# A change to a kernel

A Trainium2 kernel in Tile for eight cores. Each change is traced through the code before it is run; then its result is given, and at the end why.

## The inputs

From the reference program:

~~~python
D_MODEL = 1024
BATCH = 1
SEQ = 512
DEPTH = 2
H_ATTN = 8
D_ATTN = 64
ATTN_QK = H_ATTN * 2 * D_ATTN
ATTN_V = H_ATTN * 2 * D_ATTN
Q_BLOCK = 128
N_BUCKETS = 32
MAX_DISTANCE = 128
H_MLSTM = 4
DK_MLSTM = 128
DV_MLSTM = 256
MLSTM_QK = H_MLSTM * DK_MLSTM
MLSTM_V = H_MLSTM * DV_MLSTM
N_MLSTM_GATES = 4
CONV_WIDTH = 3
MLSTM_CHUNK = 64
D_FF = ((8 * D_MODEL // 3 + 255) // 256) * 256
EPS = 1e-6
SPLIT_SIZES = (ATTN_QK, ATTN_QK, ATTN_V, MLSTM_QK, MLSTM_QK, MLSTM_V, MLSTM_V,
               N_MLSTM_GATES * H_MLSTM, D_MODEL, D_MODEL)
D_IN = 2 * ATTN_QK + ATTN_V + 2 * MLSTM_QK + 2 * MLSTM_V + N_MLSTM_GATES * H_MLSTM + 2 * D_MODEL
kernel_name = 'hybrid_diffattn_mlstm_encoder'
_drawn_inputs = setup_float32
def setup_float32(seed: int = 0) -> dict:
    key = jax.random.key(0)
    ks = jax.random.split(key, 24)
    nrm = jax.random.normal
    D = D_MODEL
    def gain(k, n):
        return 1.0 + 0.05 * nrm(k, (DEPTH, n), jnp.float32)
    ib = 0.1 * nrm(ks[13], (DEPTH, 2, H_MLSTM), jnp.float32)
    fb = jnp.linspace(3.0, 6.0, H_MLSTM, dtype=jnp.float32) + 0.1 * nrm(ks[14], (DEPTH, 2, H_MLSTM), jnp.float32)
    return {
        'x': nrm(ks[0], (BATCH, SEQ, D), jnp.float32),
        'rel_bias': 0.5 * nrm(ks[1], (N_BUCKETS, H_ATTN), jnp.float32),
        'ln_mix_pre': gain(ks[2], D),
        'ln_mix_post': gain(ks[3], D),
        'ln_ffn_pre': gain(ks[4], D),
        'ln_ffn_post': gain(ks[5], D),
        'w_in': nrm(ks[6], (DEPTH, D, D_IN), jnp.float32) * D ** -0.5,
        'lambda_q1': 0.1 * nrm(ks[7], (DEPTH, D_ATTN), jnp.float32),
        'lambda_k1': 0.1 * nrm(ks[8], (DEPTH, D_ATTN), jnp.float32),
        'lambda_q2': 0.1 * nrm(ks[9], (DEPTH, D_ATTN), jnp.float32),
        'lambda_k2': 0.1 * nrm(ks[10], (DEPTH, D_ATTN), jnp.float32),
        'attn_subln': gain(ks[11], 2 * D_ATTN),
        'mlstm_conv': nrm(ks[12], (DEPTH, CONV_WIDTH, 2 * MLSTM_QK), jnp.float32) * CONV_WIDTH ** -0.5,
        'mlstm_gate_bias': jnp.concatenate([ib, fb], axis=1),
        'mlstm_norm': gain(ks[15], MLSTM_V),
        'w_branch_attn': nrm(ks[16], (DEPTH, ATTN_V, D), jnp.float32) * ATTN_V ** -0.5,
        'w_branch_mlstm': nrm(ks[17], (DEPTH, MLSTM_V, D), jnp.float32) * MLSTM_V ** -0.5,
        'w_out': nrm(ks[18], (DEPTH, D, D), jnp.float32) * D ** -0.5,
        'w_gate_up': nrm(ks[19], (DEPTH, D, 2 * D_FF), jnp.float32) * D ** -0.5,
        'w_down': nrm(ks[20], (DEPTH, D_FF, D), jnp.float32) * D_FF ** -0.5,
    }
def setup_float32(seed=0):
    import zlib
    import numpy as np
    out = dict(_drawn_inputs(seed))
    spreads = {}
    factors = {'lambda_q2': 3.392}
    for name, (base, spread) in spreads.items():
        noise = np.random.default_rng([zlib.crc32(name.encode()), seed]).standard_normal(out[name].shape)
        drawn = base * np.exp(spread * noise) if base else spread * noise
        out[name] = __import__('jax').numpy.asarray(drawn.astype(out[name].dtype))
    for name, factor in factors.items():
        out[name] = (out[name] * factor).astype(out[name].dtype)
    return out
def setup_inputs():
    return {k: jnp.asarray(v).astype(jnp.bfloat16) for k, v in setup_float32(0).items()}
~~~

## The kernel

This version passes the check below. Parts that the changes do not touch are left out, as marked.

~~~python
import math
from contextlib import nullcontext
import numpy as np
import ml_dtypes
import concourse.bass as bass
from concourse import mybir
BF = mybir.dt.bfloat16
F32 = mybir.dt.float32
I32 = mybir.dt.int32
ALU = mybir.AluOpType
ACT = mybir.ActivationFunctionType
CORES = ("core_a", "core_b", "hbm")
GROUPS = [list(range(8))]
DEPTH = 2
NH = 2
HT = 256
TOK = 32
EPS = 1e-6
def input_shard_spec():
    return {
        "rel_bias": (None, CORES),
        "w_branch_attn": (None, None, CORES),
        "w_branch_mlstm": (None, None, CORES),
        "w_out": (None, CORES, None),
        "w_down": (None, CORES, None),
        "mlstm_norm": (None, CORES),
        "mlstm_gate_bias": (None, None, ("core_a", "core_b")),
    }
def _bucket_onehot():
    rel = np.arange(1024) - 511
    n = np.abs(rel)
    thr = np.array([1, 2, 3, 4, 5, 6, 7, 8, 12, 16, 23, 32, 46, 64, 91])
    b = np.searchsorted(thr, n, side="right") + np.where(rel > 0, 16, 0)
    oh = np.zeros((32, 1024), np.float32)
    oh[b, np.arange(1024)] = 8.0
    return oh
def kernel(tc, ins, outs):
# ... lines 38 to 58 left out
    brow_d = nc.dram_tensor("brow_scratch", [1, 1024], BF)
    ET = mybir.EngineType
# ... lines 61 to 69 left out
    ):
        xr = ap_.tile([64, 1024], BF, name="xr")
        for hf in range(NH):
            nc.sync.dma_start(out=xr[hf * 32 : hf * 32 + 32, :], in_=ins["x"][0, bass.ds(pid_s * TOK + hf * HT, TOK), :])
        LN = ("ln_mix_pre", "ln_mix_post", "ln_ffn_pre", "ln_ffn_post")
        vec0_r = cp.tile([16, 128], BF, name="vec0_r")
        vecs_r = cp.tile([64, 128], BF, name="vecs_r")
        cbf = cp.tile([128, 4, 128], BF, name="cbf")
        nc.scalar.dma_start(out=cbf[:], in_=c_bf[:, :, :])
        nc.scalar.dma_start(out=vec0_r[:], in_=ins[LN[0]][:, :].rearrange("l (k p) -> (l k) p", p=128))
        IDB = cbf[:, 0, :]
        JB = cbf[:, 1, :]
        maskt = cbf[:, 2:4, :]
        def win(l, c0, idx=None):
            idx = pid_s if idx is None else idx
            return ins["w_in"][l, :, bass.ds(idx * 128 + c0, 128)].rearrange("(k p) c -> p k c", p=128)
        def alloc_in(l):
            w = {}
            for nm in ("aq", "ak", "mq", "mk"):
                w[nm] = wp.tile([128, 8, 128], BF, name=f"w_{nm}{l}", tag=f"w_{nm}")
            w["tok"] = wp.tile([128, 8, 388], BF, name=f"w_tok{l}", tag="w_tok")
            w["g16"] = wp.tile([128, 8, 16], BF, name=f"w_g16{l}", tag="w_g16")
            return w
        def load_tok(l, w):
            q = nc.sync
            q.dma_start(out=w["g16"][:], in_=ins["w_in"][l, :, 6144:6160].rearrange("(k p) c -> p k c", p=128))
            q.dma_start(out=w["tok"][:, :, 0:128], in_=win(l, 2048))
            q.dma_start(out=w["tok"][:, :, 128:256], in_=win(l, 4096))
            q.dma_start(out=w["tok"][:, :, 256:384], in_=win(l, 5120))
        def fix_gates(w):
            nc.vector.tensor_copy(
                w["tok"][:, :, 384:388].unsqueeze(3),
                w["g16"][:].rearrange("p k (g h) -> p k g h", h=4)[:, :, :, bass.ds(hd_v, 1)],
            )
        def load_qk(l, w, names):
            src = {"aq": win(l, 0), "ak": win(l, 1024), "mq": win(l, 3072, hd), "mk": win(l, 3584, hd)}
            for nm in names:
                nc.sync.dma_start(out=w[nm][:], in_=src[nm])
        def alloc_mix(l, w):
            for nm in ("ga", "gm", "bra", "brm"):
                w[nm] = wp.tile([128, 8, 128], BF, name=f"w_{nm}{l}", tag=f"w_{nm}")
            w["out"] = wp.tile([128, 1024], BF, name=f"w_out{l}", tag="w_out")
        def load_mix(l, w, names):
            src = {
                "ga": win(l, 6160), "gm": win(l, 7184),
                "bra": ins["w_branch_attn"][l].rearrange("(k p) c -> p k c", p=128),
                "brm": ins["w_branch_mlstm"][l].rearrange("(k p) c -> p k c", p=128),
                "out": ins["w_out"][l],
            }
            for nm in names:
                nc.sync.dma_start(out=w[nm][:], in_=src[nm])
        def alloc_ffn(l, w):
            w["gu"] = wp.tile([128, 8, 704], BF, name=f"w_gu{l}", tag="w_gu")
            w["dn"] = wp.tile([128, 3, 1024], BF, name=f"w_dn{l}", tag="w_dn")
        def load_ffn(l, w):
            q = nc.sync
            q.dma_start(out=w["gu"][:, :, 0:352], in_=ins["w_gate_up"][l, :, bass.ds(pid_s * 352, 352)].rearrange("(k p) c -> p k c", p=128))
            q.dma_start(out=w["gu"][:, :, 352:704], in_=ins["w_gate_up"][l, :, bass.ds(pid_s * 352 + 2816, 352)].rearrange("(k p) c -> p k c", p=128))
            q.dma_start(out=w["dn"][:, 0:2, :], in_=ins["w_down"][l, 0:256, :].rearrange("(k p) c -> p k c", p=128))
            q.dma_start(out=w["dn"][0:96, 2, :], in_=ins["w_down"][l, 256:352, :])
        def holds(w, names, src):
            for nm in names:
                if nm == "out":
                    spots = [w[nm][0:1, 0:1]]
                else:
                    at = {"tok": (0, 128, 256), "gu": (0, 352)}.get(nm, (0,))
                    spots = [w[nm][0:1, 0, c : c + 1] for c in at]
                    if nm == "dn":
                        spots.append(w[nm][0:1, 2, 0:1])
                for spot in spots:
                    nc.gpsimd.tensor_copy(spot, src)
        W = [alloc_in(0), alloc_in(1) if False else None]
        load_tok(0, W[0])
        for n_, nm in enumerate(LN[1:]):
            nc.scalar.dma_start(out=vecs_r[n_ * 16 : n_ * 16 + 16, :], in_=ins[nm][:, :].rearrange("l (k p) -> (l k) p", p=128))
# ... lines 145 to 149 left out
        gbr = cp.tile([1, DEPTH * 4], BF, name="gbr")
        nc.scalar.dma_start(out=gbr[:], in_=ins["mlstm_gate_bias"][:, :, :].rearrange("l g o -> o (l g)"))
        rb = cp.tile([32, 1], BF, name="rb")
        nc.scalar.dma_start(out=rb[:], in_=ins["rel_bias"][:, :])
        onehot = cp.tile([32, 1024], BF, name="onehot")
        nc.scalar.dma_start(out=onehot[:], in_=c_oh[:, :])
        cf = cp.tile([128, 4, 128], F32, name="cf")
        ident = cf[:, 0, :]
        ones_f = cf[:, 3, :]
        lamr = cp.tile([1, 4, DEPTH * 64], BF, name="lamr")
        for n_, nm in enumerate(("lambda_q1", "lambda_k1", "lambda_q2", "lambda_k2")):
            nc.scalar.dma_start(out=lamr[:, n_, :], in_=ins[nm][:, :].rearrange("(o l) d -> o (l d)", o=1))
        ones_b = cp.tile([128, 128], BF, name="ones_b")
        nc.vector.memset(ones_b[:], 1.0)
        mean_b = cp.tile([128, 128], BF, name="mean_b")
        nc.vector.memset(mean_b[:], 1.0 / 1024)
        one = cp.tile([128, 1], F32, name="one")
        nc.vector.memset(one[:], 1.0)
        onesr = cp.tile([1, 128], F32, name="onesr")
        nc.vector.memset(onesr[:], 1.0)
        epsr = cp.tile([1, TOK], F32, name="epsr")
        nc.vector.memset(epsr[:], EPS)
        xT = [ap_.tile([128, 8, TOK], F32, name=f"xT{hf}") for hf in range(NH)]
        vec0 = cp.tile([128, 16], F32, name="vec0")
        vecs = cp.tile([128, 64], F32, name="vecs")
        def gvec(nm, l):
            n_ = LN.index(nm)
            return vec0[:, l * 8 : l * 8 + 8] if n_ == 0 else vecs[:, (2 * n_ - 2 + l) * 8 : (2 * n_ - 2 + l) * 8 + 8]
        def rsqrt_of(dst, m, n, tag):
            P = dst.shape[0]
            y = wk.tile([P, n], F32, name=f"rs_y{tag}")
            t = wk.tile([P, n], F32, name=f"rs_t{tag}")
            nc.vector.tensor_scalar(y[:].bitcast(I32), m.bitcast(I32), -0.5, float(0x5F370000), op0=ALU.mult, op1=ALU.add)
            nc.vector.scalar_tensor_tensor(t[:], y[:], 0.6155076480504195, y[:], op0=ALU.mult, op1=ALU.mult)
            nc.vector.tensor_tensor(t[:], t[:], m, op=ALU.mult)
            nc.vector.scalar_tensor_tensor(t[:], t[:], -2.0450783982827136, t[:], op0=ALU.add, op1=ALU.mult)
            nc.vector.scalar_tensor_tensor(dst, t[:], 1.8799081414701022, y[:], op0=ALU.add, op1=ALU.mult)
        def rsqrt(dst, src, scale, n, tag):
            m = wk.tile([dst.shape[0], n], F32, name=f"rs_m{tag}")
            nc.vector.tensor_scalar(m[:], src, scale, EPS, op0=ALU.mult, op1=ALU.add)
            rsqrt_of(dst, m[:], n, tag)
        def bc_t(ap2):
            return ap2.unsqueeze(2).to_broadcast([128, 8, TOK])
        def bc_k(ap2):
            return ap2.unsqueeze(1).to_broadcast([128, 8, TOK])
        def normed(src3, g, dst, hook=None):
            sq = wk.tile([128, 8, TOK], BF, name="nsq")
            nc.vector.tensor_tensor(sq[:], src3, src3, op=ALU.mult)
            ps = pav.tile([128, TOK], F32, name="av")
# ... lines 199 to 201 left out
            t = wk.tile([128, 8, TOK], F32, name="pn")
# ... lines 203 to 205 left out
            r = wk.tile([128, TOK], F32, name="nr")
            rsqrt_of(r[:], ps[:], TOK, "n")
            nc.vector.tensor_tensor(dst, t[:], bc_k(r[:]), op=ALU.mult)
        def post_norm(yT, hf, g, padded=None):
            t = wk.tile([128, 8, TOK], F32, name="pn2")
            normed(yT[:], g, t[:])
            if padded is None:
                nc.vector.tensor_tensor(xT[hf][:], xT[hf][:], t[:], op=ALU.add)
            else:
                z = padded[:]
                dst = bass.AP(tensor=z.tensor, offset=z.offset, ap=[list(z.ap[0]), [257, 4], [128, 2], [4, TOK]])
                x4, t4 = (v[:].rearrange("p (q c) t -> p q c t", c=2) for v in (xT[hf], t))
                nc.vector.tensor_tensor(dst, x4, t4, op=ALU.add)
        def pre_norm(hf, g, hook=None):
            ho = wk.tile([128, TOK, 8], BF, name="hown")
            normed(xT[hf][:], g, ho[:].rearrange("p t k -> p k t"), hook)
            return ho
        def gather_start(*pairs, stream=None):
            with tc.collective(replica_groups=GROUPS, shared_outs=[d for d, _ in pairs], sems=len(pairs), stream=stream) as cc:
                waits = []
                for (d, x), recv in zip(pairs, cc.sems):
                    inc = cc.remote_dma_broadcast_einops(d, x, remote_sem=recv, repeat="R p f -> S p R f")
                    waits.append((cc, recv, inc, d))
            def wait():
                for cc, recv, inc, d in waits:
                    cc.wait_inc(recv, inc, acquire=[d])
            return wait
        class Exchange:
            def __init__(self, outs_, stream):
                self.block = tc.collective(replica_groups=GROUPS, shared_outs=outs_, sems=len(outs_), stream=stream)
                self.cc = self.block.__enter__()
                self.sems = iter(self.cc.sems)
            def gather(self, dst, src):
                recv = next(self.sems)
                inc = self.cc.remote_dma_broadcast_einops(dst, src, remote_sem=recv, repeat="R p f -> S p R f")
                return lambda: self.cc.wait_inc(recv, inc, acquire=[dst])
            def gather_h(self, t, ho):
                return self.gather(t[:].rearrange("p r t k -> p r (t k)"), ho[:].rearrange("p t k -> p (t k)"))
            def close(self):
                self.block.__exit__(None, None, None)
        def rs_start(hf):
            dst, src = yT[hf][:], part[hf][:]
            with tc.collective(
                replica_groups=GROUPS, shared_outs=[dst], shared_ins=[src], sems=1, stream=f"rs{hf}"
            ) as cc:
                (recv,) = cc.sems
                inc = cc.remote_dma_broadcast_einops(
                    dst, src.rearrange("p m (s t) -> p m s t", s=8), remote_sem=recv,
                    reduce="R p m S t -> S p m t", op=ALU.add,
                )
            return lambda: cc.wait_inc(recv, inc, acquire=[dst], acquire_for_writing=[src])
        def flat2(t):
            return t[:].rearrange("p r t k -> p r (t k)")
        def gather_h(t, ho):
            return gather_start((flat2(t), ho[:].rearrange("p t k -> p (t k)")))
        def h_tile(name, hf):
            return ap_.tile([128, 8, TOK, 8], BF, name=f"{name}{hf}", tag=f"{name}{hf}")
        def warm(n, pool=pav, name="av"):
            ps = pool.tile([128, 512], F32, name=name)
            for _ in range(n):
                nc.tensor.matmul(ps[:], IDB, tbias[:, 0:512], start=True, stop=True)
        def flat(t):
            return t[:].rearrange("p r t k -> p (r t) k")
        alloc_mix(0, W[0])
        alloc_ffn(0, W[0])
        with tc.manual_schedule(**ordered):
            v0ps = psc.tile([128, 16], BF, name="s")
            xtp = psc.tile([128, 8, 64], BF, name="s")
# ... lines 274 to 280 left out
            start = Exchange([t[:].rearrange("p r t k -> p r (t k)") for t in cur], None)
            wait0 = start.gather_h(cur[0], ho)
            nc.vector.tensor_copy(xT[1][:], xtp[:, :, 32:64])
            ho = pre_norm(1, gvec("ln_mix_pre", 0))
            wait1 = start.gather_h(cur[1], ho)
            start.close()
            wait0()
# ... lines 288 to 295 left out
            vps = psc.tile([128, 64], BF, name="s")
# ... lines 297 to 299 left out
        for hf in range(NH):
            t = cp.tile([128, 8, 128], BF, name=f"xz{hf}")
            nc.gpsimd.memset(t[:], 0.0)
            xz.append(t)
        zi = cp.tile([128, 4, 33], F32, name="zi")
        nc.vector.memset(zi[:], 0.0)
        ex = cp.tile([128, 2, 4], F32, name="ex")
        nc.vector.memset(ex[:], 0.0)
        M = cp.tile([33, 512], BF, name="M")
        nc.vector.memset(M[:], 0.0)
        vM = cp.tile([128, 4, 129], BF, name="vM")
        nc.vector.memset(vM[:, :, 128:129], 1.0)
        raws = []
        for nm in ("mqp", "mkp"):
            t = cp.tile([128, 514], BF, name=nm)
# ... lines 315 to 317 left out
        def inproj(l):
            w = W[l]
            a = dict(
                qT=ap_.tile([128, 512], BF, name="qT"), kT=ap_.tile([128, 512], BF, name="kT"),
                vA=ap_.tile([128, 4, 128], BF, name="vA"), sgo=ap_.tile([128, 4, 132], F32, name="sgo"),
                G=ap_.tile([128, 4, 4], F32, name="G"),
                tga=ap_.tile([128, 512], BF, name="tga"), tgm=ap_.tile([128, 512], BF, name="tgm"),
            )
            def copy(on_act, dst, src):
                if on_act:
                    nc.scalar.activation(dst, src, ACT.Copy)
                else:
                    nc.vector.tensor_copy(dst, src)
            def proj_steps(nm, hf, ps):
                def step(k):
                    return lambda: nc.tensor.matmul(
                        ps, w[nm][:, k, :], flat(cur[hf])[:, :, k], start=(k == 0), stop=(k == 7)
                    )
                return [step(k) for k in range(8)]
            def projT(nm, hf):
                ps = pp.tile([128, HT], F32, name="pp")[:]
                for step in proj_steps(nm, hf, ps):
                    step()
                return ps
            def tok_steps(b, ps):
                hf, b2 = divmod(b, 2)
                def step(k):
                    def go():
                        lhs = flat(cur[hf])[:, b2 * 128 : b2 * 128 + 128, k]
                        nc.tensor.matmul(ps, lhs, w["tok"][:, k, 0 : ps.shape[1]], start=(k == 0), stop=(k == 7))
                        if k == 0 and hf == 0:
                            nc.tensor.matmul(
                                ps[:, 384:388], ones_b[0:1, :], gbr[:, 4 * l : 4 * l + 4], start=False, stop=False,
                                skip_group_check=True,
                            )
                    return go
                return [step(k) for k in range(8)]
            def tok_evac(b, ps, on_act):
                if b < 2:
                    copy(True, a["G"][:, b, :], ps[:, 384:388])
                nc.scalar.activation(a["sgo"][:, b, 0 : ps.shape[1] - 256], ps[:, 256:], ACT.Tanh, scale=0.5)
                copy(on_act, vM[:, b, 0:128], ps[:, 128:256])
                copy(on_act, a["vA"][:, b, :], ps[:, 0:128])
            def tok(b):
                ps = pp.tile([128, 388], F32, name="pp")[:]
                for step in tok_steps(b, ps):
                    step()
                tok_evac(b, ps, True)
            def raw(n_, hf):
                copy(True, raws[n_][:, 1 + hf * HT : 1 + (hf + 1) * HT], projT(("mq", "mk")[n_], hf))
            def qk_evac(nm, hf, ps, on_act):
                copy(on_act, a["qT" if nm == "aq" else "kT"][:, hf * HT : (hf + 1) * HT], ps)
            def aq(hf):
                qk_evac("aq", hf, projT("aq", hf), True)
            def ak(hf):
                qk_evac("ak", hf, projT("ak", hf), True)
            def gates0():
                ps = pav.tile([128, 2, 4], F32, name="av")
                for b2 in range(2):
                    for k in range(8):
                        lhs = flat(cur[1])[:, b2 * 128 : b2 * 128 + 128, k]
                        nc.tensor.matmul(ps[:, b2, :], lhs, w["tok"][:, k, 384:388], start=(k == 0), stop=False)
                    nc.tensor.matmul(
                        ps[:, b2, :], ones_b[0:1, :], gbr[:, 4 * l : 4 * l + 4], start=False, stop=True
                    )
                nc.vector.tensor_copy(a["G"][:, 2:4, :], ps[:])
            fab = wk.tile([128, 4, 2], F32, name="fab")
            lf = wk.tile([128, 2, 4], F32, name="lf")
            def log_gates(hf):
                bs = slice(2 * hf, 2 * hf + 2)
                x = a["G"][:, bs, 2:4]
                nc.vector.scalar_tensor_tensor(fab[:, bs, :], x, -1.0, x, op0=ALU.mult, op1=ALU.min)
                nc.scalar.activation(fab[:, bs, :], fab[:, bs, :], ACT.Exp)
                nc.scalar.activation(fab[:, bs, :], fab[:, bs, :], ACT.Ln, bias=one[:, 0:1])
                nc.vector.scalar_tensor_tensor(
                    lf[:, :, bs].rearrange("p d b -> p b d"), x, 0.0, fab[:, bs, :], op0=ALU.min, op1=ALU.subtract
                )
            def gates1():
                zero = zi[:, 0, 1:2].to_broadcast([128, 3])
                nc.vector.tensor_tensor_scan(ex[:, 0, 1:4], zero, lf[:, 0, 0:3], 0.0, op0=ALU.add, op1=ALU.add)
                nc.vector.tensor_tensor_scan(ex[:, 1, 2::-1], zero, lf[:, 1, 3:0:-1], 0.0, op0=ALU.add, op1=ALU.add)
                a["lf"] = lf
            a["qm"] = ap_.tile([128, 512], BF, name="qm")
            a["km"] = ap_.tile([128, 512], BF, name="km")
            def conv(n_, hf):
                lo, hi = (0, 255) if hf == 0 else (255, 512)
                c = psc.tile([128, hi - lo], F32, name="s")
# ... lines 405 to 408 left out
                th = wk.tile([128, 257], BF, name="convt")
                nc.scalar.activation(th[:, 0 : hi - lo], c[:], ACT.Tanh, scale=0.5)
                dst = (a["qm"], a["km"])[n_]
                def silu():
                    nc.vector.scalar_tensor_tensor(
                        dst[:, lo:hi], th[:, 0 : hi - lo], 1.0, c[:], op0=ALU.add, op1=ALU.mult
                    )
                return silu
            def gates_out(hf, which):
                sl = slice(hf * HT, (hf + 1) * HT)
                nm, dst = (("ga", a["tga"]), ("gm", a["tgm"]))[which]
                nc.scalar.activation(dst[:, sl], projT(nm, hf), ACT.Tanh, scale=0.5)
            def gates2():
                F = pav.tile([128, 2, 4], F32, name="av")
                for d in range(2):
                    nc.tensor.matmul(F[:, d, :], cf[:, 1 + d, :], a["lf"][:, d, :], start=True, stop=False)
                    nc.tensor.matmul(F[:, d, :], ones_f, ex[:, d, :], start=False, stop=True)
                a["F"] = F
            def gates3():
                F = a["F"]
                a_c = ap_.tile([128, 2, 4], F32, name="a_c")
                Fs = ap_.tile([128, 2, 4], F32, name="Fs")
                nc.vector.tensor_copy(Fs[:], F[:])
                nc.vector.tensor_tensor(a_c[:], a["G"][:, :, 0:2].rearrange("p b d -> p d b"), Fs[:], op=ALU.subtract)
                nc.vector.tensor_copy(zi[:, :, 0:33:32], a_c[:].rearrange("p d b -> p b d"))
                ar = pp.tile([33, 512], F32, name="pp")
                for b in range(4):
                    nc.tensor.transpose(ar[:, b * 128 : (b + 1) * 128], zi[:, b, :], ident)
                a.update(a_c=a_c, Fs=Fs, ar=ar)
            a.update(proj_steps=proj_steps, tok_steps=tok_steps, tok_evac=tok_evac, qk_evac=qk_evac)
            a.update(gates0=gates0, gates_out=gates_out, gates1=gates1, gates2=gates2, gates3=gates3, conv=conv, projT=projT, tok=tok, raw=raw, aq=aq, ak=ak, log_gates=log_gates)
            return a
        def log_set():
            nc.scalar.preload_act_table_set("natural_log_exp_and_others")
            A["log_gates"](0)
        def second_half():
            A["gates0"]()
            A["log_gates"](1)
            A["raw"](0, 1)
            A["gates1"]()
            A["gates2"]()
            A["raw"](1, 1)
            nc.scalar.preload_act_table_set("exp_and_others")
            A["gates3"]()
            A["silu"] = [A["conv"](n_, 1) for n_ in range(2)]
        with tc.manual_schedule(**ordered):
            convd = cp.tile([128, DEPTH, 6, 128], BF, name="convd")
            for l in range(DEPTH):
                for c in range(6):
                    col = (48 if c < 3 else 54) + 3 * l + c % 3
                    nc.vector.tensor_scalar(convd[:, l, c, :], IDB, vecs[:, col : col + 1], None, op0=ALU.mult)
            mnorm = cp.tile([128, DEPTH], F32, name="mnorm")
            nc.vector.tensor_scalar(mnorm[:], vecs[:, 60:62], 0.5, None, op0=ALU.mult)
            subln = cp.tile([128, DEPTH], F32, name="subln")
# ... lines 463 to 465 left out
            brow = cp.tile([1, 1024], BF, name="brow")
            for n_ in range(2):
                bps = psc.tile([1, 512], F32, name="s")
# ... lines 469 to 471 left out
            tflip = cp.tile([128, 896], BF, name="tflip")
            nc.scalar.dma_start(out=tflip[:], in_=bass.AP(tensor=brow_d, offset=0, ap=[[1, 128], [1, 896]]))
            A = inproj(0)
# ... lines 475 to 484 left out
            lamp = cp.tile([1, 2, DEPTH, 64], F32, name="lamp")
# ... lines 486 to 489 left out
            lams = cp.tile([1, 2 * DEPTH], F32, name="lams")
            nc.vector.tensor_reduce(lams[:], lamp[:].rearrange("o n l d -> o (n l) d"), axis=mybir.AxisListType.X, op=ALU.add)
            lame = cp.tile([1, 2 * DEPTH], F32, name="lame")
            nc.scalar.activation(lame[:], lams[:], ACT.Exp)
            lamd = cp.tile([1, DEPTH], F32, name="lamd")
            nc.vector.tensor_tensor(lamd[:], lame[:, DEPTH : 2 * DEPTH], lame[:, 0:DEPTH], op=ALU.subtract)
            lps = pav.tile([128, DEPTH], F32, name="av")
            nc.tensor.matmul(lps[:], ones_f[0:1, :], lamd[:], start=True, stop=True)
            nlam = cp.tile([128, DEPTH], F32, name="nlam")
# ... lines 499 to 502 left out
            tbias = cp.tile([128, 896], BF, name="tbias")
            for n_ in range(2):
                bps2 = psc.tile([128, 448], F32, name="s")
# ... lines 506 to 508 left out
        for l in range(DEPTH):
# ... lines 510 to 514 left out
            P, NMX, SM, O, OSS = {}, {}, {}, {}, {}
            def att_mm(qb, pool, name):
                NMX[qb] = []
                for c in range(2):
                    s = pool.tile([128, 512], F32, name=name)
                    nc.tensor.matmul(
                        s[:], qT[c * 64 : c * 64 + 64, qb * 128 : (qb + 1) * 128], kT[c * 64 : c * 64 + 64, :],
                        start=True, stop=True,
                    )
                    NMX[qb].append(s)
            def att_max(qb):
                P[qb] = ap_.tile([128, 2, 512], BF, name=f"p{qb}")
                SM[qb] = wk.tile([128, 2], F32, name="smx")
                nmx = wk.tile([128, 2], F32, name="nmx")
                for c in range(2):
                    sb_ = wk.tile([128, 512], F32, name="sb")
                    nc.vector.tensor_tensor_reduce(
                        out=sb_[:], in0=NMX[qb][c][:], in1=tbias[:, 384 - 128 * qb : 896 - 128 * qb], scale=-0.125,
                        scalar=1e30, op0=ALU.add, op1=ALU.min, accum_out=nmx[:, c : c + 1],
                    )
                    nc.scalar.activation(
                        P[qb][:, c, :], sb_[:], ACT.Exp, scale=-1.0, bias=nmx[:, c : c + 1],
                        accum_out=SM[qb][:, c : c + 1],
                    )
            def att_s(qb):
                att_mm(qb, psc, "s")
                att_max(qb)
            def att_t(qb):
                p, sm = P[qb], SM[qb]
                rr = ap_.tile([128, 2], F32, name=f"rr{qb}")
                cc_ = wk.tile([128, 1], F32, name="ccf")
                dg = wk.tile([128, 128], BF, name="dgl")
                nc.vector.reciprocal(rr[:], sm[:])
                nc.vector.scalar_tensor_tensor(
                    cc_[:], rr[:, 1:2], nlam[:, l : l + 1], sm[:, 0:1], op0=ALU.mult, op1=ALU.mult
                )
                nc.vector.tensor_scalar(dg[:], IDB, cc_[:], None, op0=ALU.mult)
                tp = psc.tile([128, 4, 128], F32, name="s")
                for kb in range(4):
                    ks = slice(kb * 128, (kb + 1) * 128)
                    nc.tensor.matmul(tp[:, kb, :], p[:, 0, ks], IDB, start=True, stop=False)
                    nc.tensor.matmul(tp[:, kb, :], p[:, 1, ks], dg[:], start=False, stop=True)
                paT = wk.tile([128, 4, 128], BF, name="paT")
                nc.scalar.activation(paT[:], tp[:], ACT.Copy)
                O[qb] = (paT, rr)
            def att_v(qb):
                paT, rr = O[qb]
                o = pav.tile([128, 128], F32, name="av")
                for kb in range(4):
                    nc.tensor.matmul(o[:], paT[:, kb, :], vA[:, kb, :], start=(kb == 0), stop=(kb == 3))
                oj = wk.tile([128, 128], BF, name="oj")
                if qb % 2 == 0:
                    OSS[qb // 2] = wk.tile([128, 2], F32, name="oss")
                nc.scalar.activation(
                    oj[:], o[:], ACT.Square, scale=rr[:, 0:1], accum_out=OSS[qb // 2][:, qb % 2 : qb % 2 + 1]
                )
                O[qb] = (o, rr)
            aG = [ap_.tile([128, 8, HT], BF, name=f"aG{hf}") for hf in range(NH)]
            def att_piece(hf):
                ors = wk.tile([128, 2], F32, name="ors")
                rsqrt(ors[:], OSS[hf][:], 1.0 / 128, 2, "o")
                tp2 = pp.tile([128, 2, 128], BF, name="pp")
                for b2 in range(2):
                    o, rr = O[hf * 2 + b2]
                    an = wk.tile([128, 128], BF, name="an")
                    nc.vector.tensor_scalar(an[:], o[:], rr[:, 0:1], ors[:, b2 : b2 + 1], op0=ALU.mult, op1=ALU.mult)
                    nc.tensor.transpose(tp2[:, b2, :], an[:], IDB)
                aT = wk.tile([128, HT], BF, name="aT")
# ... lines 583 to 595 left out
            S = {}
            for silu in A["silu"]:
                silu()
            for jb in (1, 2, 0, 3):
                pool, name = (pav, "av") if jb == 3 else (psc, "s")
                S[jb] = pool.tile([128, 512], F32, name=name)
            def scores(jb):
                nc.tensor.matmul(S[jb][:], km[:, jb * 128 : (jb + 1) * 128], qm[:], start=True, stop=True)
            mb = [pp.tile([128, 512], F32, name="pp") for _ in range(2)]
            spare = pp.tile([128, 512], F32, name="pp")
            ws = [[None] * 4 for _ in range(2)]
            fl = ap_.tile([128, 2, 4], F32, name="fl")
            def max_rows(d):
                nc.tensor.matmul(mb[d][:], ones_b[32 * d : 32 * d + 1, :], M[32 * d : 32 * d + 1, :], start=True, stop=True)
            def mask(d, jb):
                nc.tensor.matmul(
                    mb[d][:, jb * 128 : jb * 128 + 128], IDB, maskt[:, d, :], start=False, stop=True, skip_group_check=True
                )
            WT = {}
            def span(d, jb):
                return slice(jb * 128, 512) if d == 0 else slice(0, jb * 128 + 128)
            def weights_exp(d, jb):
                WT[d] = wk.tile([128, 512], F32, name=f"wt{d}")
                full = span(d, jb)
                nc.scalar.activation(WT[d][:, full], mb[d][:, full], ACT.Exp, scale=-1.0, bias=a_c[:, d, jb : jb + 1])
            def weights_mul(d, jb):
                full = span(d, jb)
                wst = ap_.tile([128, 512], BF, name=f"ws{d}{jb}")
                nc.vector.scalar_tensor_tensor(
                    wst[:, full], S[jb][:, full], 0.25 * 128 ** -0.5, WT[d][:, full], op0=ALU.mult, op1=ALU.mult
                )
                ws[d][jb] = wst
            gates_out = A["gates_out"]
            late = pav.tile([128, 512], F32, name="av")
# ... lines 630 to 634 left out
            def filler(n):
                for _ in range(n):
                    next(fill)()
# ... lines 638 to 671 left out
            weights_exp(0, 3)
            A["tok_evac"](3, spare[:, 0:384], False)
            A["qk_evac"]("aq", 1, qk1[0], True)
            weights_mul(1, 1)
            mask(1, 0)
# ... lines 677 to 680 left out
            weights_mul(1, 0)
            A["qk_evac"]("ak", 1, qk1[1], True)
            nc.scalar.activation(fl[:], fl[:], ACT.Exp, scale=-1.0)
            ssG = ap_.tile([128, 8, 4], F32, name="ssG")
            mG = [ap_.tile([128, 8, HT], BF, name=f"mG{hf}") for hf in range(NH)]
            hG2 = [h_tile("hH", hf) for hf in range(NH)]
            part = [ap_.tile([128, 8, HT], BF, name=f"part{hf}") for hf in range(NH)]
            yT = [ap_.tile([128, 8, TOK], BF, name=f"yT{hf}") for hf in range(NH)]
            mixes = Exchange([ssG[:], mG[0][:], aG[0][:], mG[1][:]], "m")
            send = mixes.gather
            hm = ap_.tile([128, 4, 128], BF, name="hm")
            hss = ap_.tile([128, 4], F32, name="hss")
            den = wk.tile([128, 4, 2], F32, name="den")
            den2 = wk.tile([128, 4, 2], F32, name="den2")
            AV = [None] * 4
            for ib, pool, name in ((3, pp, "pp"), (0, pav, "av"), (2, pp, "pp"), (1, pav, "av")):
                av = pool.tile([128, 2, 129], F32, name=name)
# ... lines 698 to 706 left out
            GT = {}
            def gate_mm(nm, hf, pool, name):
                ps = pool.tile([128, HT], F32, name=name)
                for step in A["proj_steps"](nm, hf, ps[:]):
                    step()
                GT[nm, hf] = ps
            def gate_tanh(nm, hf):
                dst = tga if nm == "ga" else tgm
                nc.scalar.activation(dst[:, hf * HT : (hf + 1) * HT], GT[nm, hf][:], ACT.Tanh, scale=0.5)
# ... lines 716 to 719 left out
            for pr in (order4[0:2], order4[2:4]):
# ... lines 721 to 727 left out
                for ib in pr:
                    hts[ib] = ap_.tile([128, 128], F32, name=f"ht{ib}")
                    nc.scalar.activation(hts[ib][:], AV[ib][:, 0, 0:128], ACT.Copy, scale=den[:, ib, 0:1])
            for ib in order4:
                hu = ap_.tile([128, 128], F32, name=f"hu{ib}")
# ... lines 733 to 735 left out
                hj = wk.tile([128, 128], BF, name="oj")
                nc.scalar.activation(hj[:], hu[:], ACT.Square, scale=1.0 / 16, accum_out=hss[:, ib : ib + 1])
                hus[ib] = hu
            wait_ss = send(ssG[:], hss[:])
            gate_tanh("ga", 0)
            att_max(0)
            gate_tanh("gm", 0)
            att_mm(1, psc, "s")
            gate_mm("ga", 1, pav, "av")
            att_mm(2, pp, "pp")
            gate_mm("gm", 1, psc, "s")
            for ib in range(4):
                nc.vector.scalar_tensor_tensor(hm[:, ib, :], sgo[:, ib, 0:128], 1.0, hus[ib][:], op0=ALU.add, op1=ALU.mult)
            att_max(1)
            gate_tanh("ga", 1)
            gate_tanh("gm", 1)
            att_t(0)
            att_t(1)
            att_v(0)
            wait_ss()
            pair = wk.tile([128, 1, 4], F32, name="pair")
            nc.vector.scalar_tensor_tensor(
                pair[:], ssG[:, bass.ds(hd_v * 2, 1), :], EPS, ssG[:, bass.ds(hd_v * 2 + 1, 1), :],
                op0=ALU.add, op1=ALU.add,
            )
            hrs = wk.tile([128, 4], F32, name="hrs")
            rsqrt_of(hrs[:], pair[:, 0, :], 4, "h")
            att_v(1)
            mT = wk.tile([128, NH, HT], BF, name="mT")
            hn = wk.tile([128, 4, 128], BF, name="hn")
            def mix_m(hf):
                pm_ = pp.tile([128, HT], F32, name="pp")
                for k in range(8):
                    nc.tensor.matmul(pm_[:], w["brm"][:, k, :], mG[hf][:, k, :], start=(k == 0), stop=(k == 7))
                return pm_
            def mix_a(hf):
                pa_ = pp.tile([128, HT], F32, name="pp")
                for k in range(8):
                    nc.tensor.matmul(pa_[:], w["bra"][:, k, :], aG[hf][:, k, :], start=(k == 0), stop=(k == 7))
                return pa_
            def m_piece(hf):
                tp2 = pp.tile([128, 2, 128], BF, name="pp")
                for b in (hf * 2, hf * 2 + 1):
                    nc.vector.tensor_scalar(hn[:, b, :], hm[:, b, :], hrs[:, b : b + 1], None, op0=ALU.mult)
                    nc.tensor.transpose(tp2[:, b % 2, :], hn[:, b, :], IDB)
                nc.scalar.activation(
                    mT[:, hf, :], tp2[:].rearrange("p a b -> p (a b)"), ACT.Copy, scale=mnorm[:, l : l + 1]
                )
                return mG[hf][:], mT[:, hf, :]
# ... lines 785 to 796 left out
            wait_a0()
            def evac_part(dst, ps, m2, act_only=False):
                if act_only or m2 % 2 == 0:
                    nc.scalar.activation(dst, ps, ACT.Copy, scale=0.5)
                else:
                    nc.vector.tensor_scalar(dst, ps, 0.5, None, op0=ALU.mult)
            def mix_merge(hf, pa_, pm_):
                sl = slice(hf * HT, (hf + 1) * HT)
                t1 = wk.tile([128, HT], F32, name="mg1")
                t2 = wk.tile([128, HT], F32, name="mg2")
                mg = wk.tile([128, HT], BF, name="mg")
                nc.vector.scalar_tensor_tensor(t2[:], tgm[:, sl], 1.0, pm_[:], op0=ALU.add, op1=ALU.mult)
                nc.vector.scalar_tensor_tensor(t1[:], tga[:, sl], 1.0, pa_[:], op0=ALU.add, op1=ALU.mult)
                nc.vector.tensor_tensor(mg[:], t1[:], t2[:], op=ALU.add)
                return mg
            def mix_out(hf, mg):
                for m2 in range(4):
                    ps = pp.tile([128, 2, HT], F32, name="pp")
                    for m in range(2):
                        mm = m2 * 2 + m
                        nc.tensor.matmul(ps[:, m, :], w["out"][:, mm * 128 : (mm + 1) * 128], mg[:], start=True, stop=True)
                    evac_part(part[hf][:, m2 * 2 : m2 * 2 + 2, :], ps[:], m2, hf == 1)
                return rs_start(hf)
            ACTS = {}
            def ffn_mm(hf, m):
                n_ = 128 if m < 2 else 96
                pg = pp.tile([128, HT], F32, name="pp")
                pu = pp.tile([128, HT], F32, name="pp")
                for off, ps in ((0, pg), (352, pu)):
                    for k in range(8):
                        nc.tensor.matmul(
                            ps[0:n_, :], w["gu"][:, k, off + m * 128 : off + m * 128 + n_], flat(hG2[hf])[:, :, k],
                            start=(k == 0), stop=(k == 7),
                        )
                return n_, pg, pu
            def ffn_act(hf, m, n_, pg, pu):
                if m == 0:
                    ACTS[hf] = wk.tile([128, 3, HT], BF, name="ffact")
                act = ACTS[hf]
                th = wk.tile([128, HT], BF, name="ffth")
                t1 = wk.tile([128, HT], F32, name="fft1")
                nc.scalar.activation(th[0:n_, :], pg[0:n_, :], ACT.Tanh, scale=0.5)
                nc.vector.scalar_tensor_tensor(t1[0:n_, :], th[0:n_, :], 1.0, pg[0:n_, :], op0=ALU.add, op1=ALU.mult)
                nc.vector.tensor_tensor(act[0:n_, m, :], t1[0:n_, :], pu[0:n_, :], op=ALU.mult)
            def ffn_up(hf, ms):
                for m in ms:
                    ffn_act(hf, m, *ffn_mm(hf, m))
            def ffn_down(hf, ms):
                act = ACTS[hf]
                for m2 in ms:
                    ps = pp.tile([128, 2, HT], F32, name="pp")
                    for m in range(2):
                        mm = m2 * 2 + m
                        for k in range(3):
                            n_ = 128 if k < 2 else 96
                            nc.tensor.matmul(
                                ps[:, m, :], w["dn"][0:n_, k, mm * 128 : (mm + 1) * 128], act[0:n_, k, :],
                                start=(k == 0), stop=(k == 2),
                            )
                    evac_part(part[hf][:, m2 * 2 : m2 * 2 + 2, :], ps[:], m2, hf == 1)
                if 3 in ms:
                    return rs_start(hf)
# ... lines 859 to 868 left out
            w0()
            post_norm(yT[0], 0, gvec("ln_mix_post", l))
            wait_a1()
            pa_ = mix_a(1)
            mgs = []
            ho = pre_norm(0, gvec("ln_ffn_pre", l), lambda: mgs.append(mix_merge(1, pa_, pm_)))
            g0 = mixes.gather_h(hG2[0], ho)
            mixes.close()
            w1 = mix_out(1, mgs[0])
            warm(6)
            g0()
            if nxt:
                W[l + 1] = alloc_in(l + 1)
                holds(W[l + 1], ("g16", "tok"), hG2[0][0:1, 0, 0, 0:1])
                load_tok(l + 1, W[l + 1])
            ffn_up(0, (0, 1))
            w1()
            post_norm(yT[1], 1, gvec("ln_mix_post", l))
            up2 = ffn_mm(0, 2)
            ho = pre_norm(1, gvec("ln_ffn_pre", l), lambda: ffn_act(0, 2, *up2))
            g1 = gather_h(hG2[1], ho)
            g1()
            hN = [h_tile("hG" if nxt else "oG", hf) for hf in range(NH)]
            if nxt:
                holds(W[l + 1], ("mq",), hG2[1][0:1, 0, 0, 0:1])
                load_qk(l + 1, W[l + 1], ("mq",))
            w0 = ffn_down(0, (0, 1, 2, 3))
            ffn_up(1, (0, 1, 2))
            w0()
            if nxt:
                fix_gates(W[l + 1])
                alloc_mix(l + 1, W[l + 1])
                alloc_ffn(l + 1, W[l + 1])
                holds(W[l + 1], ("mk", "aq", "ak", "ga", "gm"), yT[0][0:1, 0, 0:1])
                load_qk(l + 1, W[l + 1], ("mk", "aq", "ak"))
                load_mix(l + 1, W[l + 1], ("ga", "gm"))
            post_norm(yT[0], 0, gvec("ln_ffn_post", l), None if nxt else xz[0])
            def last(hf):
                ops_ = psc.tile([128, 256], F32, name="s")
                for c in range(2):
                    for q in range(4):
                        nc.tensor.matmul(
                            ops_[:, c * 128 : c * 128 + 128], xz[hf][:, 2 * q + c, :], IDB, start=(q == 0), stop=(q == 3)
                        )
                oo = wk.tile([128, 256], BF, name="oo")
                nc.vector.tensor_copy(oo[:], ops_[:])
                oG = hN[hf][:].rearrange("p r t k -> p r (t k)")
                return oG, gather_start((oG, oo[:]))
            def store(hf, oG):
                nc.sync.dma_start(
                    out=out[0, hf * HT : (hf + 1) * HT, :].rearrange("(r t) (q f) -> (t q) r f", t=TOK, q=4),
                    in_=oG,
                )
# ... lines 922 to 924 left out
            if nxt:
# ... lines 926 to 930 left out
                A = inproj(l + 1)
                warm(9)
                A["tok"](0)
                post_norm(yT[1], 1, gvec("ln_ffn_post", l))
                A["tok"](1)
                A["raw"](0, 0)
                ho = pre_norm(1, gvec("ln_mix_pre", l + 1))
                g1 = gather_h(cur[1], ho)
                A["raw"](1, 0)
                A["conv"](0, 0)()
                A["conv"](1, 0)()
                A["aq"](0)
                A["ak"](0)
                log_set()
                warm(3)
                g1()
                rest = ("brm", "bra", "out", "gu", "dn")
                holds(W[l + 1], rest, cur[1][0:1, 0, 0, 0:1])
                load_mix(l + 1, W[l + 1], ("brm", "bra", "out"))
                load_ffn(l + 1, W[l + 1])
                second_half()
            else:
                w1 = ffn_down(1, (2, 3))
                oG0, g0 = last(0)
                w1()
                g0()
                store(0, oG0)
                post_norm(yT[1], 1, gvec("ln_ffn_post", l), xz[1])
                oG1, g1 = last(1)
                g1()
# ... lines 961 to 963 left out
~~~

## The check

Each version is built for the chip and then run in the instruction-level simulator with its race detector on. The run must end, and the outputs must be finite and agree with the reference within bounds. A version can fail by a data race, a semaphore race, a deadlock, NaN or inf, wrong values, a read of memory that it has not written, or a refusal by the build. The simulator fills memory that was never written with NaN and refuses most reads of bytes that still belong to an earlier tile. Tile gives a tile its slot at its first write; tiles of one tag take their slots in the order in which the code first writes them, while other ready work may be reordered; a deadlock over slots is found when the kernel is built.

## Change 1, to the kernel above

~~~diff
--- before.py
+++ after.py
@@ -105,10 +105,10 @@
             src = {"aq": win(l, 0), "ak": win(l, 1024), "mq": win(l, 3072, hd), "mk": win(l, 3584, hd)}
             for nm in names:
                 nc.sync.dma_start(out=w[nm][:], in_=src[nm])
-        def alloc_mix(l, w):
-            for nm in ("ga", "gm", "bra", "brm"):
-                w[nm] = wp.tile([128, 8, 128], BF, name=f"w_{nm}{l}", tag=f"w_{nm}")
-            w["out"] = wp.tile([128, 1024], BF, name=f"w_out{l}", tag="w_out")
+        def alloc_mix(l, w, names=("ga", "gm", "bra", "brm", "out")):
+            for nm in names:
+                shape = [128, 1024] if nm == "out" else [128, 8, 128]
+                w[nm] = wp.tile(shape, BF, name=f"w_{nm}{l}", tag=f"w_{nm}")
         def load_mix(l, w, names):
             src = {
                 "ga": win(l, 6160), "gm": win(l, 7184),
@@ -138,7 +138,7 @@
                         spots.append(w[nm][0:1, 2, 0:1])
                 for spot in spots:
                     nc.gpsimd.tensor_copy(spot, src)
-        W = [alloc_in(0), alloc_in(1) if False else None]
+        W = [alloc_in(0), None]
         load_tok(0, W[0])
         for n_, nm in enumerate(LN[1:]):
             nc.scalar.dma_start(out=vecs_r[n_ * 16 : n_ * 16 + 16, :], in_=ins[nm][:, :].rearrange("l (k p) -> (l k) p", p=128))
@@ -363,8 +363,16 @@
                 for step in tok_steps(b, ps):
                     step()
                 tok_evac(b, ps, True)
+            def raw_steps(n_, hf):
+                ps = pp.tile([128, HT], F32, name="pp")[:]
+                return ps, proj_steps(("mq", "mk")[n_], hf, ps)
+            def raw_evac(n_, hf, ps):
+                copy(True, raws[n_][:, 1 + hf * HT : 1 + (hf + 1) * HT], ps)
             def raw(n_, hf):
-                copy(True, raws[n_][:, 1 + hf * HT : 1 + (hf + 1) * HT], projT(("mq", "mk")[n_], hf))
+                ps, steps = raw_steps(n_, hf)
+                for step in steps:
+                    step()
+                raw_evac(n_, hf, ps)
             def qk_evac(nm, hf, ps, on_act):
                 copy(on_act, a["qT" if nm == "aq" else "kT"][:, hf * HT : (hf + 1) * HT], ps)
             def aq(hf):
@@ -435,7 +443,7 @@
                 for b in range(4):
                     nc.tensor.transpose(ar[:, b * 128 : (b + 1) * 128], zi[:, b, :], ident)
                 a.update(a_c=a_c, Fs=Fs, ar=ar)
-            a.update(proj_steps=proj_steps, tok_steps=tok_steps, tok_evac=tok_evac, qk_evac=qk_evac)
+            a.update(raw_steps=raw_steps, raw_evac=raw_evac, proj_steps=proj_steps, tok_steps=tok_steps, tok_evac=tok_evac, qk_evac=qk_evac)
             a.update(gates0=gates0, gates_out=gates_out, gates1=gates1, gates2=gates2, gates3=gates3, conv=conv, projT=projT, tok=tok, raw=raw, aq=aq, ak=ak, log_gates=log_gates)
             return a
         def log_set():
@@ -445,9 +453,14 @@
             A["gates0"]()
             A["log_gates"](1)
             A["raw"](0, 1)
+            ps, steps = A["raw_steps"](1, 1)
+            for step in steps[0:4]:
+                step()
             A["gates1"]()
             A["gates2"]()
-            A["raw"](1, 1)
+            for step in steps[4:8]:
+                step()
+            A["raw_evac"](1, 1, ps)
             nc.scalar.preload_act_table_set("exp_and_others")
             A["gates3"]()
             A["silu"] = [A["conv"](n_, 1) for n_ in range(2)]
@@ -681,6 +694,10 @@
             weights_mul(1, 0)
             A["qk_evac"]("ak", 1, qk1[1], True)
             nc.scalar.activation(fl[:], fl[:], ACT.Exp, scale=-1.0)
+            if nxt:
+                W[l + 1] = alloc_in(l + 1)
+                load_qk(l + 1, W[l + 1], ("mq", "mk"))
+                load_tok(l + 1, W[l + 1])
             ssG = ap_.tile([128, 8, 4], F32, name="ssG")
             mG = [ap_.tile([128, 8, HT], BF, name=f"mG{hf}") for hf in range(NH)]
             hG2 = [h_tile("hH", hf) for hf in range(NH)]
@@ -753,6 +770,11 @@
             att_t(1)
             att_v(0)
             wait_ss()
+            if nxt:
+                alloc_mix(l + 1, W[l + 1], ("ga",))
+                holds(W[l + 1], ("aq", "ak", "ga"), ssG[0:1, 0, 0:1])
+                load_qk(l + 1, W[l + 1], ("aq", "ak"))
+                load_mix(l + 1, W[l + 1], ("ga",))
             pair = wk.tile([128, 1, 4], F32, name="pair")
             nc.vector.scalar_tensor_tensor(
                 pair[:], ssG[:, bass.ds(hd_v * 2, 1), :], EPS, ssG[:, bass.ds(hd_v * 2 + 1, 1), :],
@@ -878,30 +900,24 @@
             warm(6)
             g0()
             if nxt:
-                W[l + 1] = alloc_in(l + 1)
-                holds(W[l + 1], ("g16", "tok"), hG2[0][0:1, 0, 0, 0:1])
-                load_tok(l + 1, W[l + 1])
+                alloc_mix(l + 1, W[l + 1], ("gm", "brm", "bra", "out"))
+                holds(W[l + 1], ("gm", "brm", "bra", "out"), hG2[0][0:1, 0, 0, 0:1])
+                load_mix(l + 1, W[l + 1], ("gm", "brm", "bra", "out"))
             ffn_up(0, (0, 1))
             w1()
             post_norm(yT[1], 1, gvec("ln_mix_post", l))
             up2 = ffn_mm(0, 2)
-            ho = pre_norm(1, gvec("ln_ffn_pre", l), lambda: ffn_act(0, 2, *up2))
+            ho = pre_norm(1, gvec("ln_ffn_pre", l))
             g1 = gather_h(hG2[1], ho)
+            ffn_act(0, 2, *up2)
             g1()
             hN = [h_tile("hG" if nxt else "oG", hf) for hf in range(NH)]
-            if nxt:
-                holds(W[l + 1], ("mq",), hG2[1][0:1, 0, 0, 0:1])
-                load_qk(l + 1, W[l + 1], ("mq",))
             w0 = ffn_down(0, (0, 1, 2, 3))
             ffn_up(1, (0, 1, 2))
             w0()
             if nxt:
                 fix_gates(W[l + 1])
-                alloc_mix(l + 1, W[l + 1])
                 alloc_ffn(l + 1, W[l + 1])
-                holds(W[l + 1], ("mk", "aq", "ak", "ga", "gm"), yT[0][0:1, 0, 0:1])
-                load_qk(l + 1, W[l + 1], ("mk", "aq", "ak"))
-                load_mix(l + 1, W[l + 1], ("ga", "gm"))
             post_norm(yT[0], 0, gvec("ln_ffn_post", l), None if nxt else xz[0])
             def last(hf):
                 ops_ = psc.tile([128, 256], F32, name="s")
@@ -944,9 +960,7 @@
                 log_set()
                 warm(3)
                 g1()
-                rest = ("brm", "bra", "out", "gu", "dn")
-                holds(W[l + 1], rest, cur[1][0:1, 0, 0, 0:1])
-                load_mix(l + 1, W[l + 1], ("brm", "bra", "out"))
+                holds(W[l + 1], ("gu", "dn"), cur[1][0:1, 0, 0, 0:1])
                 load_ffn(l + 1, W[l + 1])
                 second_half()
             else:
~~~

### Trace

1. Hunks in order.
   - (a) `alloc_mix` takes names. Tags `w_ga`, `w_gm`, `w_bra`, `w_brm`, `w_out` keep their shapes.
   - (b) `alloc_in(1) if False else None` becomes `None`.
   - (c) `raw` splits into `raw_steps` (one `pp` bank) and `raw_evac`.
   - (d) `a.update` exports both.
   - (e) `second_half` runs steps 0-3 of raw(1,1), then `gates1`, `gates2`, then steps 4-7 and the copy.
   - (f) After `fl`'s Exp: `alloc_in(l + 1)`, and loads of mq, mk, g16 and tok with no holds.
   - (g) After `wait_ss()`: ga allocated; aq, ak, ga held on `ssG`, then loaded.
   - (h) After `g0()`: gm, brm, bra, out held on `hG2[0]`, then loaded. `ffn_act(0, 2, ...)` moves from the hook to after `gather_h`. The mq hold goes.
   - (i) After ffn `w0()`: only `fix_gates` and `alloc_ffn` remain.
   - (j) At the layer's end only gu and dn are held and loaded.

2. (a), (b). The default tuple allocates the same five tiles for layer 0. `"out"` gets [128, 1024], the others [128, 8, 128]. The conditional with `False` always gave `None`. Nothing changes here.

3. (c), (d). Are names bound before use? `second_half` looks up `A["raw_steps"]`, put there by the first `a.update` of `inproj`. `raw_evac` writes `raws[n_][:, 1 + hf * HT : 1 + (hf + 1) * HT]`; for (1,1) that is columns 257 to 512 of `mkp`, the same slice as before. `step(k)` binds k by its argument, so slices [0:4] and [4:8] cover k = 0..7, with start on 0 and stop on 7.

4. (e). Does `gates2` in the middle of an open group destroy its bits? The group is [128, 256] F32 in a `pp` bank. `gates2` writes `F = pav.tile(...)`, a different pool. Tile pads a PSUM tile to a bank, and two live tiles do not share one. The Trainium skill's PSUM page says a `first_mm` clears only the bank holding the output, so the `start=True` of F leaves the `pp` bank's bits alone. Steps 4-7 therefore accumulate.
   Does the pause block itself? PE waits in `gates2` for `ex` and `lf`: Vector scans fed by `log_gates(1)`, which needs G from `gates0`, all issued earlier. None needs step 4. The next `pp` tile is `ar` in `gates3`, after `raw_evac`, so the `pp` first-write order is unchanged.

5. (f). `W[l + 1]` is new at l = 0 only; `W` has two entries, so index 1 exists. The definition of `nxt` lies in left-out lines; the printed lines do not show whether it stands above this place, and no failure is read from that.
   Can the first writes get their slots if each tag has one slot (the pool's line is left out)? Layer 0 readers:
   - mq, mk: `raw(n, 0)` and `raw(n, 1)`. `A["silu"]`, made at the end of `second_half`, is consumed near the top of the layer, so these matmuls are earlier.
   - tok: last by `tok_steps` for blocks 2 and 3 in the filler. `A["tok_evac"](3, spare[:, 0:384], False)` stands before the loads; block 2's evacuation is in left-out lines, but its PE steps come from the same filler, and nothing printed later reads tok for layer 0.
   - g16: read by `fix_gates(W[0])` before `gates0` could use columns 384:388.
   Each DMA thus waits only for work earlier in the code, and no slot cycle arises.

6. Without holds, is the overwrite ordered against old readers? The first write into the tile is the DMA on the sync queue, and it carries the slot's release wait. The later tok pieces (128:256, 256:384) follow from the same issuing engine, whose sequencer does that wait before issuing; the DMA page says semaphore waits happen on the issuing sequencer. The pieces are disjoint, so their unordered completion does no harm.
   `fix_gates` writes 384:388 from Vector. It needs the g16 DMA, which is issued before the tok pieces, so could it outrun old PE reads of 384:388? It stands after ffn `w0()`, and Vector has by then consumed results such as `pm_` from matmuls issued long after the tok steps; matmuls complete in program order. That orders the write behind the old reads.

7. (g). aq and ak: layer 0's second-half projections are evacuated by `qk_evac("aq", 1, ...)` and `qk_evac("ak", 1, ...)`, both earlier. ga: `gate_mm("ga", 1, pav, "av")` and the tanh of half 0 stand before `wait_ss()`. Releases precede.
   Is the hold legal? `ssG[0:1, 0, 0:1]` is [1, 1] F32 in SBUF and the spot `w[nm][0:1, 0, 0:1]` is [1, 1] BF in SBUF. GpSimd touches no PSUM here, and `tensor_copy` may change the dtype.
   Who wrote `ssG` before that read? The peers' broadcasts; `wait_ss` runs `cc.wait_inc(recv, inc, acquire=[dst])` with dst `ssG[:]`, immediately above. The Vector read for `pair` depends on the same acquire.
   Could GpSimd block a send that a peer needs? The hold needs every core's `send(ssG[:], hss[:])`, which is earlier in every core's order; mG and aG sends come later on every core. No core waits for a later send, so no ring forms. The extra reader of `ssG` joins that tile's accessors before reuse in layer 1.

8. (h), weights. gm: `gate_mm("gm", 1, psc, "s")` is far earlier. brm: `pm_` is an argument of the hook that runs before `g0`. bra: `pa_ = mix_a(1)` precedes. out: `w1 = mix_out(1, mgs[0])` precedes `g0()`. All last readers stand before the holds. `holds` takes the 2-D branch for "out", `w[nm][0:1, 0:1]`, and index 0 for the other three. `hG2[0]` is acquired by `g0()`. GpSimd may wait for PE's mix_out matmuls, but the reduce sends of `rs_start(1)` are already issued, so `w1()` is not held up by this.

9. (h), the moved `ffn_act`. `up2` holds two `pp` tiles. Between its matmuls and the new place stand `pre_norm` and `gather_h`; printed parts of `normed` use `pav` and `wk`. The next `pp` tile is in `ffn_down`, after `ffn_act`. `ACTS[0]` was made at m = 0 in `ffn_up(0, (0, 1))`, and m = 2 fills rows 0:96, which is what `ffn_down` reads for k = 2 with n_ = 96. Part of `normed` is left out, but the default `hook=None` is already taken by `post_norm`.

10. (i), (j). Every layer 1 name has one load: mq, mk, g16, tok at (f); aq, ak, ga at (g); gm, brm, bra, out at (h); gu, dn at the end. None is loaded twice or dropped. `inproj(1)` and `A["tok"](0)` come after all but gu and dn, whose allocation and hold remain in order. `fix_gates(W[l + 1])` still precedes `A["tok"](0)`. No wait was removed with the holds: `g1()` and `w0()` remain.

11. At l = 1 `nxt` is false, so no new load runs and `W[2]` is never touched. No tag or shape grew, so no space sum is needed.

12. Weighing: no fault followed from the printed lines. The riskiest new access is the unheld DMA into tok and mq/mk slots while layer 0 is running; it is closed by the old readers standing earlier in code, with `A["tok_evac"](3, spare[:, 0:384], False)` before it, and by the slot release on the sync queue. Next is the GpSimd read of `ssG`, closed by `wait_ss()`. The forecast is that the version passes; the remaining doubt lies in the left-out pool and `nxt` lines.

Verdict before the run: it passes the check (chance of passing: 86 in 100).

### Result

The version passed the check.

## Why change 1 passed

A near version failed with a data race:

~~~text
concourse.bass_interp.WorkerRaceCondition: Worker process crashed during simulation: 1 (exit code 1), 2 (exit code 1), 3 (exit code 1), 4 (exit code 1), 5 (exit code 1), 6 (exit code 1), 7 (exit code 1), 8 (exit code 1)
Worker 1 raised bass_rust.RaceCondition: Multi-core race on ssG_645: prior op issued by core 0, current op issued by core 0 (detected on core 0)
READ(ssG_645) without proper synchronization with prior op WRITE(ssG_645) that updates collective_2_88 to 2, but this READ only waited on collective_2_88 >= 0.
[cut]
~~~

From that version to this one:

~~~diff
--- before.py
+++ after.py
@@ -767,4 +767,8 @@
             gate_tanh("ga", 1)
             gate_tanh("gm", 1)
+            att_t(0)
+            att_t(1)
+            att_v(0)
+            wait_ss()
             if nxt:
                 alloc_mix(l + 1, W[l + 1], ("ga",))
@@ -772,8 +776,4 @@
                 load_qk(l + 1, W[l + 1], ("aq", "ak"))
                 load_mix(l + 1, W[l + 1], ("ga",))
-            att_t(0)
-            att_t(1)
-            att_v(0)
-            wait_ss()
             pair = wk.tile([128, 1, 4], F32, name="pair")
             nc.vector.scalar_tensor_tensor(
~~~

The place most easily broken is the new GpSimd read of `ssG[0:1, 0, 0:1]` in `holds(W[l + 1], ("aq", "ak", "ga"), ...)`. The peers' pushes fill `ssG`. The deciding rule is the tool's: `cc.wait_inc(recv, inc, acquire=[dst])` executes nothing by itself, and of the reads and writes of `dst` only those that come after it in the code wait for the count. Here `wait_ss()` stands above `holds`, so the copies wait for all 16 counts, 2 from each of 8 senders.

The near version differs only in the place of `att_t(0)`, `att_t(1)`, `att_v(0)` and `wait_ss()`, which it put after the `holds` block. The copy was then an earlier access that the declaration did not cover. Its message says so: the READ of `ssG_645` "only waited on collective_2_88 >= 0", while the WRITE "updates collective_2_88 to 2", one sender's push. The printed part of the message names the buffer and the pair of kinds, not the instruction. The READ is a holds copy: only the `holds` block changed sides of `wait_ss()` between the two versions, and the other printed reader, `pair`, follows `wait_ss()` in both.

On a chip such a copy could run before the pushes land. It would also lose its purpose of delaying the loads, though its value is later overwritten by them (not run).

The trace in hindsight. Step 7 decided it: it asked who writes `ssG` and closed on `wait_ss()` standing above the copy. One detail in step 4 is false: "`ex` and `lf`: Vector scans". Only `ex` comes from `tensor_tensor_scan`; `lf` is written by `scalar_tensor_tensor` inside `log_gates`. The conclusion stands. Step 8's "reduce sends" is also wrong in kind: a broadcast with `reduce=` is a read, in which each core pulls its slice from all 8 sources; it is still issued before the holds, so that conclusion stands too.

Steps 5, 7, 8 and 11 rest partly on left-out lines: the filler holding layer 0's last tok, aq and ak matmuls, the call that makes half 1's `pm_`, and `nxt`. Step 9 rests on `normed` in part. The pass settles that `nxt` is bound before its first new use and that the slots free without a cycle in the build.

To carry over. When a new read of a collective's destination is added as a timing hold, check that it stands after that buffer's `cc.wait_inc(..., acquire=[...])` call in the code, because the declaration covers only later accesses.
